# Finer-grained tail of each layer's expert phase (PSUM evacuation and output transposes) and of the final output store

A Trainium2 kernel in raw Bass, reviewed for correctness before it was run.

## The reference

~~~python
import math
import jax, jax.numpy as jnp
from jax import lax
import numpy as np
D_MODEL = 1024
BATCH = 1
SEQ = 256
DEPTH = 2
CHUNK = 64
Q_BLOCK = 128
HEAD_DIM = 64
FOX_HEADS = D_MODEL // (2 * HEAD_DIM)
FOX_WIDTH = FOX_HEADS * HEAD_DIM
DIFF_HEADS = D_MODEL // (4 * HEAD_DIM)
DIFF_V_DIM = 2 * HEAD_DIM
DIFF_QK_WIDTH = DIFF_HEADS * 2 * HEAD_DIM
DIFF_OUT = DIFF_HEADS * DIFF_V_DIM
SWA_Q_HEADS = D_MODEL // (2 * HEAD_DIM)
SWA_KV_HEADS = 2
SWA_GROUP = SWA_Q_HEADS // SWA_KV_HEADS
SWA_WINDOW = 128
SWA_CHUNKS = SWA_WINDOW // CHUNK
SWA_Q_WIDTH = SWA_Q_HEADS * HEAD_DIM
SWA_KV_WIDTH = SWA_KV_HEADS * HEAD_DIM
CHK_HEADS = D_MODEL // (2 * HEAD_DIM)
CHK_WIDTH = CHK_HEADS * HEAD_DIM
CHK_LEFT = 8
CHK_BAND = (CHK_LEFT + 1) * CHUNK
CHK_REL_CLIP = 256
EVEN_WIDTHS = (FOX_WIDTH, FOX_WIDTH, FOX_WIDTH, FOX_HEADS, DIFF_QK_WIDTH, DIFF_QK_WIDTH, DIFF_OUT)
EVEN_IN = 3 * FOX_WIDTH + FOX_HEADS + 2 * DIFF_QK_WIDTH + DIFF_OUT
EVEN_OUT = FOX_WIDTH + DIFF_OUT
ODD_WIDTHS = (SWA_Q_WIDTH, SWA_KV_WIDTH, SWA_KV_WIDTH, CHK_WIDTH, CHK_WIDTH, CHK_WIDTH)
ODD_IN = SWA_Q_WIDTH + 2 * SWA_KV_WIDTH + 3 * CHK_WIDTH
ODD_OUT = SWA_Q_WIDTH + CHK_WIDTH
T5_BUCKETS = 32
T5_MAX_DIST = 512
T5_HEADS = SWA_Q_HEADS
PEER_HEADS = 8
PEER_NKEYS = 128
PEER_EXPERTS = PEER_NKEYS * PEER_NKEYS
PEER_TOPK = 16
PEER_DQ = 256
PEER_TOK_BLOCK = 128
NORM_EPS = 1e-6
NEG_INF = -1e30
kernel_name = 'hybrid_chunk_causal_fox_diff_swa_chunked_peer'
def rmsnorm(x, g):
    xf = x.astype(jnp.float32)
    y = xf * lax.rsqrt(jnp.mean(xf * xf, axis=-1, keepdims=True) + NORM_EPS)
    return (y * g.astype(jnp.float32)).astype(x.dtype)
def split_cols(a, widths):
    outs, start = [], 0
    for w in widths:
        outs.append(a[..., start:start + w])
        start += w
    return outs
def t5_bucket(rel):
    nb = T5_BUCKETS // 2
    max_exact = nb // 2
    ret = jnp.where(rel > 0, nb, 0)
    n = jnp.abs(rel)
    nf = jnp.maximum(n, 1).astype(jnp.float32)
    large = max_exact + (jnp.log(nf / max_exact) / math.log(T5_MAX_DIST / max_exact)
                         * (nb - max_exact)).astype(jnp.int32)
    large = jnp.minimum(large, nb - 1)
    return ret + jnp.where(n < max_exact, n, large)
def even_mixer(h, w_in, w_out, f_bias, lam_vecs, subln_g, t5_table, layer_idx):
    b, s, _ = h.shape
    nqb = s // Q_BLOCK
    f32 = jnp.float32
    proj = jnp.einsum('bsd,de->bse', h, w_in)
    fq, fk, fv, fg, dq, dk, dv = split_cols(proj, EVEN_WIDTHS)
    fq = fq.reshape(b, s, FOX_HEADS, HEAD_DIM)
    fk = fk.reshape(b, s, FOX_HEADS, HEAD_DIM)
    fv = fv.reshape(b, s, FOX_HEADS, HEAD_DIM)
    log_f = jax.nn.log_sigmoid(fg.astype(f32) + f_bias.astype(f32))
    cum_f = jnp.cumsum(log_f, axis=1)
    cum_fk = cum_f.transpose(0, 2, 1)
    dq = dq.reshape(b, s, DIFF_HEADS, 2, HEAD_DIM)
    dk = dk.reshape(b, s, DIFF_HEADS, 2, HEAD_DIM)
    dv = dv.reshape(b, s, DIFF_HEADS, DIFF_V_DIM)
    lv = lam_vecs.astype(f32)
    lam_init = 0.8 - 0.6 * math.exp(-0.3 * layer_idx)
    lam = jnp.exp(jnp.sum(lv[0] * lv[1])) - jnp.exp(jnp.sum(lv[2] * lv[3])) + lam_init
    kpos = jnp.arange(s)
    kchunk = kpos // CHUNK
    t5_d = t5_table[:, :DIFF_HEADS].T.astype(f32)
    scale = HEAD_DIM ** -0.5
    def to_blocks(a):
        return jnp.moveaxis(a.reshape((b, nqb, Q_BLOCK) + a.shape[2:]), 1, 0)
    def block(args):
        fq_i, cf_i, dq_i, qpos = args
        sf = jnp.einsum('bqhd,bkhd->bhqk', fq_i, fk, preferred_element_type=f32) * scale
        sf = sf + cf_i.transpose(0, 2, 1)[..., None] - cum_fk[:, :, None, :]
        sf = jnp.where(kpos[None, :] <= qpos[:, None], sf, NEG_INF)
        pf = jax.nn.softmax(sf, axis=-1).astype(fv.dtype)
        of = jnp.einsum('bhqk,bkhd->bqhd', pf, fv)
        sd = jnp.einsum('bqhmd,bkhmd->bhmqk', dq_i, dk, preferred_element_type=f32) * scale
        sd = sd + t5_d[:, t5_bucket(kpos[None, :] - qpos[:, None])][None, :, None]
        sd = jnp.where(kchunk[None, :] <= (qpos // CHUNK)[:, None], sd, NEG_INF)
        pd = jax.nn.softmax(sd, axis=-1)
        pd = (pd[:, :, 0] - lam * pd[:, :, 1]).astype(dv.dtype)
        od = jnp.einsum('bhqk,bkhe->bqhe', pd, dv)
        od = rmsnorm(od, subln_g) * (1.0 - lam_init)
        return (of.reshape(b, Q_BLOCK, FOX_WIDTH), od.reshape(b, Q_BLOCK, DIFF_OUT).astype(of.dtype))
    qpos_blocks = kpos.reshape(nqb, Q_BLOCK)
    of, od = lax.map(block, (to_blocks(fq), to_blocks(cum_f), to_blocks(dq), qpos_blocks))
    of = jnp.moveaxis(of, 0, 1).reshape(b, s, FOX_WIDTH)
    od = jnp.moveaxis(od, 0, 1).reshape(b, s, DIFF_OUT)
    return jnp.einsum('bse,ed->bsd', jnp.concatenate([of, od], axis=-1), w_out)
def odd_mixer(h, w_in, w_out, sinks, rel_table, t5_table):
    b, s, _ = h.shape
    nc = s // CHUNK
    f32 = jnp.float32
    proj = jnp.einsum('bsd,de->bse', h, w_in)
    sq, sk, sv, cq, ck, cv = split_cols(proj, ODD_WIDTHS)
    scale = HEAD_DIM ** -0.5
    ci = jnp.arange(CHUNK)
    band = SWA_CHUNKS * CHUNK
    q = sq.reshape(b, nc, CHUNK, SWA_KV_HEADS, SWA_GROUP, HEAD_DIM)
    def band_gather(a):
        ap = jnp.pad(a, ((0, 0), ((SWA_CHUNKS - 1) * CHUNK, 0), (0, 0), (0, 0)))
        ap = ap.reshape(b, nc + SWA_CHUNKS - 1, CHUNK, SWA_KV_HEADS, HEAD_DIM)
        return jnp.concatenate([ap[:, j:j + nc] for j in range(SWA_CHUNKS)], axis=2)
    kb = band_gather(sk.reshape(b, s, SWA_KV_HEADS, HEAD_DIM))
    vb = band_gather(sv.reshape(b, s, SWA_KV_HEADS, HEAD_DIM))
    jpos = jnp.arange(band)
    rel = jpos[None, :] - (SWA_CHUNKS - 1) * CHUNK - ci[:, None]
    t5b = t5_table.astype(f32)[t5_bucket(rel)].transpose(2, 0, 1).reshape(SWA_KV_HEADS, SWA_GROUP, CHUNK, band)
    valid = (jnp.arange(nc)[:, None] * CHUNK - (SWA_CHUNKS - 1) * CHUNK + jpos[None, :]) >= 0
    sc = jnp.einsum('bcikgd,bcjkd->bkgcij', q, kb, preferred_element_type=f32) * scale
    sc = sc + t5b[:, :, None]
    sc = jnp.where(valid[:, None, :], sc, NEG_INF)
    sink = sinks.astype(f32).reshape(SWA_KV_HEADS, SWA_GROUP)[None, :, :, None, None, None]
    m = jnp.maximum(jnp.max(sc, axis=-1, keepdims=True), sink)
    e = jnp.exp(sc - m)
    p = e / (jnp.sum(e, axis=-1, keepdims=True) + jnp.exp(sink - m))
    oc = jnp.einsum('bkgcij,bcjkd->bcikgd', p.astype(sv.dtype), vb).reshape(b, s, SWA_Q_WIDTH)
    qd = jnp.moveaxis(cq.reshape(b, nc, CHUNK, CHK_HEADS, HEAD_DIM), 1, 0)
    pad = CHK_LEFT * CHUNK
    kp = jnp.pad(ck.reshape(b, s, CHK_HEADS, HEAD_DIM), ((0, 0), (pad, 0), (0, 0), (0, 0)))
    vp = jnp.pad(cv.reshape(b, s, CHK_HEADS, HEAD_DIM), ((0, 0), (pad, 0), (0, 0), (0, 0)))
    jb = jnp.arange(CHK_BAND)
    rel_d = pad + ci[:, None] - jb[None, :]
    bias_d = rel_table.astype(f32)[jnp.clip(rel_d, -CHK_REL_CLIP, CHK_REL_CLIP) + CHK_REL_CLIP].transpose(2, 0, 1)
    def chunk_step(args):
        q_c, c_idx = args
        k_c = lax.dynamic_slice_in_dim(kp, c_idx * CHUNK, CHK_BAND, axis=1)
        v_c = lax.dynamic_slice_in_dim(vp, c_idx * CHUNK, CHK_BAND, axis=1)
        s_c = jnp.einsum('bihd,bjhd->bhij', q_c, k_c, preferred_element_type=f32) * scale + bias_d
        s_c = jnp.where((c_idx * CHUNK - pad + jb) >= 0, s_c, NEG_INF)
        p_c = jax.nn.softmax(s_c, axis=-1).astype(v_c.dtype)
        return jnp.einsum('bhij,bjhd->bihd', p_c, v_c).reshape(b, CHUNK, CHK_WIDTH)
    od = lax.map(chunk_step, (qd, jnp.arange(nc)))
    od = jnp.moveaxis(od, 0, 1).reshape(b, s, CHK_WIDTH)
    return jnp.einsum('bse,ed->bsd', jnp.concatenate([oc, od], axis=-1), w_out)
def peer(h, w_q, sub_keys, u_tab, v_tab):
    b, s, d = h.shape
    t = b * s
    f32 = jnp.float32
    xt = h.reshape(t, d)
    q = jnp.einsum('td,de->te', xt, w_q).reshape(t, PEER_HEADS, 2, PEER_DQ // 2)
    sc = jnp.einsum('thpd,hpnd->thpn', q, sub_keys, preferred_element_type=f32)
    v1, i1 = lax.top_k(sc[:, :, 0], PEER_TOPK)
    v2, i2 = lax.top_k(sc[:, :, 1], PEER_TOPK)
    cand = (v1[..., :, None] + v2[..., None, :]).reshape(t, PEER_HEADS, PEER_TOPK * PEER_TOPK)
    cand_idx = (i1[..., :, None] * PEER_NKEYS + i2[..., None, :]).reshape(t, PEER_HEADS, PEER_TOPK * PEER_TOPK)
    top_v, top_pos = lax.top_k(cand, PEER_TOPK)
    eidx = jnp.take_along_axis(cand_idx, top_pos, axis=-1)
    gates = jax.nn.softmax(top_v, axis=-1)
    nb = t // PEER_TOK_BLOCK
    hk = PEER_HEADS * PEER_TOPK
    def blk(args):
        xb, ib, gb = args
        a = jnp.einsum('tkd,td->tk', u_tab[ib], xb, preferred_element_type=f32)
        a = jax.nn.gelu(a, approximate=False) * gb
        return jnp.einsum('tk,tkd->td', a.astype(xb.dtype), v_tab[ib])
    out = lax.map(blk, (xt.reshape(nb, PEER_TOK_BLOCK, d),
                        eidx.reshape(nb, PEER_TOK_BLOCK, hk),
                        gates.reshape(nb, PEER_TOK_BLOCK, hk)))
    return out.reshape(b, s, d)
def setup_inputs(seed: int = 0) -> dict:
    key = jax.random.key(seed)
    ks = jax.random.split(key, 24)
    n_even = (DEPTH + 1) // 2
    n_odd = DEPTH // 2
    f32 = jnp.float32
    def nrm(k, shape, sc):
        return jax.random.normal(k, shape, f32) * sc
    inv = D_MODEL ** -0.5
    return {
        'x': nrm(ks[0], (BATCH, SEQ, D_MODEL), 1.0),
        'c': nrm(ks[1], (BATCH, D_MODEL), 1.0),
        't5_bias': nrm(ks[2], (T5_BUCKETS, T5_HEADS), 0.5),
        'norm_mix': 1.0 + nrm(ks[3], (DEPTH, D_MODEL), 0.05),
        'norm_ffn': 1.0 + nrm(ks[4], (DEPTH, D_MODEL), 0.05),
        'w_mod': nrm(ks[5], (DEPTH, D_MODEL, 6 * D_MODEL), 0.5 * inv),
        'b_mod': nrm(ks[6], (DEPTH, 6 * D_MODEL), 0.02),
        'even_w_in': nrm(ks[7], (n_even, D_MODEL, EVEN_IN), inv),
        'even_w_out': nrm(ks[8], (n_even, EVEN_OUT, D_MODEL), EVEN_OUT ** -0.5),
        'fox_f_bias': 3.0 + nrm(ks[9], (n_even, FOX_HEADS), 0.5),
        'diff_lambda': nrm(ks[10], (n_even, 4, HEAD_DIM), 0.1),
        'diff_subln': 1.0 + nrm(ks[11], (n_even, DIFF_V_DIM), 0.05),
        'odd_w_in': nrm(ks[12], (n_odd, D_MODEL, ODD_IN), inv),
        'odd_w_out': nrm(ks[13], (n_odd, ODD_OUT, D_MODEL), ODD_OUT ** -0.5),
        'swa_sinks': nrm(ks[14], (n_odd, SWA_Q_HEADS), 0.5),
        'chunk_rel_bias': nrm(ks[15], (n_odd, 2 * CHK_REL_CLIP + 1, CHK_HEADS), 0.5),
        'peer_w_q': nrm(ks[16], (DEPTH, D_MODEL, PEER_HEADS * PEER_DQ), inv),
        'peer_sub_keys': nrm(ks[17], (DEPTH, PEER_HEADS, 2, PEER_NKEYS, PEER_DQ // 2), (PEER_DQ // 2) ** -0.5),
        'peer_u': nrm(ks[18], (DEPTH, PEER_EXPERTS, D_MODEL), inv),
        'peer_v': nrm(ks[19], (DEPTH, PEER_EXPERTS, D_MODEL), 0.25),
        'final_norm': 1.0 + nrm(ks[20], (D_MODEL,), 0.05),
    }
def reference(x, c, t5_bias, norm_mix, norm_ffn, w_mod, b_mod,
              even_w_in, even_w_out, fox_f_bias, diff_lambda, diff_subln,
              odd_w_in, odd_w_out, swa_sinks, chunk_rel_bias,
              peer_w_q, peer_sub_keys, peer_u, peer_v, final_norm):
    cs = jax.nn.silu(c)
    for l in range(DEPTH):
        mod = jnp.einsum('bd,de->be', cs, w_mod[l]) + b_mod[l]
        sh1, sc1, g1, sh2, sc2, g2 = jnp.split(mod, 6, axis=-1)
        h = rmsnorm(x, norm_mix[l]) * (1.0 + sc1[:, None]) + sh1[:, None]
        j = l // 2
        if l % 2 == 0:
            y = even_mixer(h, even_w_in[j], even_w_out[j], fox_f_bias[j], diff_lambda[j],
                           diff_subln[j], t5_bias, l)
        else:
            y = odd_mixer(h, odd_w_in[j], odd_w_out[j], swa_sinks[j], chunk_rel_bias[j], t5_bias)
        x = x + g1[:, None] * y
        h = rmsnorm(x, norm_ffn[l]) * (1.0 + sc2[:, None]) + sh2[:, None]
        x = x + g2[:, None] * peer(h, peer_w_q[l], peer_sub_keys[l], peer_u[l], peer_v[l])
    return rmsnorm(x, final_norm)
_drawn_inputs = setup_inputs
def setup_inputs(seed=0):
    import zlib
    import numpy as np
    out = dict(_drawn_inputs(seed))
    spreads = {}
    factors = {'norm_mix': 4.233,
     'norm_ffn': 4.187,
     'diff_lambda': 3.19,
     'diff_subln': 5.349,
     'swa_sinks': 64.0,
     'chunk_rel_bias': 3.287}
    for name, (base, spread) in spreads.items():
        noise = np.random.default_rng([zlib.crc32(name.encode()), seed]).standard_normal(out[name].shape)
        drawn = base * np.exp(spread * noise) if base else spread * noise
        out[name] = __import__('jax').numpy.asarray(drawn.astype(out[name].dtype))
    for name, factor in factors.items():
        out[name] = (out[name] * factor).astype(out[name].dtype)
    return out
~~~

## The kernel before

This version passed the check below.

Parts that the change does not touch are left out, as marked.

~~~python
import math
from contextlib import ExitStack
import numpy as np
import concourse.bass as bass
from concourse import mybir
ALU = mybir.AluOpType
ACT = mybir.ActivationFunctionType
F32 = mybir.dt.float32
F32R = mybir.dt.float32r
BF16 = mybir.dt.bfloat16
U32 = mybir.dt.uint32
AX_X = mybir.AxisListType.X
P = 128
D = 1024
KT = D // P
T = 256
TT = T // P
LAYERS = 2
HD = 64
CHUNK = 64
MAPS = 16
MAPW = 3 * P
PH = 8
TOPK = 16
NKEY = 128
NMOD = 6 * KT
NEG = -1e30
EPS = 1e-6
LAM_INIT = 0.8 - 0.6 * math.exp(-0.3 * 0)
RAWS = 4
SPLITS = 2
STAGES = 4
MODS = 3
FIRST_MODS = 11
LATE_MODS = 6
EARLY = 2 * KT
STREAM = 2 * NKEY
GROUPS = T // 4
GROUP_AT = 60
EXP_AT = 52
QUERY_SPLIT = (10, 12)
QUERY_STEPS = (38, 20)
MIXED_MODS = 16
MIX_STEP = 3
WQ_RING = 4
WIDE = 4
NCAND = WIDE * TOPK + (TOPK - WIDE) * 4
HALF = D // 2
QK_TILES = (16, 13)
V_WIDTHS = ((512, 512), (512, 128))
Q_TILES = (tuple(range(0, 4)) + tuple(range(8, 12)), tuple(range(0, 4)) + tuple(range(5, 9)))
GATE_COLS = 8
FOX_AT = 9
OUT_BY = ((4, 6, 7, 8), (6, 8, 10, 12))
LATE_BY = (0, 0, 1, 4, 7, 11, 15, 19, 23, 28, 32)
C_ID, C_ONE, C_IOTA = 0, P, 2 * P
C_END = 3 * P
def win_cols(l):
    return QK_TILES[l] * KT * P + sum(V_WIDTHS[l]) * KT + (GATE_COLS * KT if l == 0 else 0)
QK_AT = win_cols(0)
V_AT = QK_AT + 16 * T
BIAS_AT = (V_AT + TT * D, win_cols(1))
S_AT = 0
PT_AT = MAPS * MAPW
WOUT_AT = PT_AT + 4 * MAPW
WQ_AT = WOUT_AT + KT * D
QS_AT = QK_AT
KEYS_AT = QS_AT + 2 * 2 * T
OUT_AT = KEYS_AT
BIG = P * T
WIN_TILES = win_cols(1) // D
PIECE = D
OPEN_AT = 10
PLAIN_TILES = 2
Q_VAL, Q_IDX, Q_TOP, Q_POS, Q_REP, Q_CAND, Q_REP2 = 0, 512, 1024, 1280, 1536, 2048, 2560
Q_TMP, Q_IDF, Q_A, Q_B, Q_AF, Q_BF, Q_E, Q_G = 3072, 5120, 5632, 5888, 6144, 6400, 7168, 7424
Q_KEY = WOUT_AT
Q_HOT = WQ_AT
# ... lines 79 to 94 left out
OUT_HALVES = [(m, 0) for m in range(4)] + [(m, 1) for m in range(4)] + [(m, h) for m in range(4, KT) for h in range(2)]
# ... lines 96 to 119 left out
def build(nc, a, out):
    with ExitStack() as ctx:
        def sb(name, shape, dt=F32):
            return ctx.enter_context(nc.sbuf_tensor(name, shape, dt))
        def sem(name):
            return ctx.enter_context(nc.semaphore(name))
        big = sb("big", [P, BIG])
        raw = sb("raw", [P, RAWS, D])
        xT = raw[:, 0:2].rearrange("p a (k t) -> p (a k) t", t=T)
        hT = raw[:, 2:4].rearrange("p a (k t) -> p (a k) t", t=T)
        x_hi = sb("x_hi", [P, KT, T], F32R)
        x_lo = sb("x_lo", [P, KT, T], F32R)
# ... lines 132 to 150 left out
        bank = [ctx.enter_context(nc.psum_tensor(f"bank{i}", [P, 512], F32)) for i in range(8)]
# ... lines 152 to 189 left out
        x_store = nc.dram_tensor("x_store", (P, KT * T), F32, kind="Internal").ap()
        s_store = nc.dram_tensor("s_store", (NKEY, P, T), F32, kind="Internal").ap()
        gates = big[:].rearrange("p (j t) -> p j t", j=NKEY)
        yt = big[:, OUT_AT:OUT_AT + TT * D].rearrange("p (t n) -> p t n", t=TT)
        cum, negcum, softp, minz = (work[0:8, n, :] for n in range(4))
        def narrow_half(l, q):
# ... lines 196 to 233 left out
        c_in = sem("c_in")
        out_done = sem("out_done")
        win_in = [sem(f"win_in{n}") for n in range(7)]
        bias_in = sem("bias_in")
# ... lines 238 to 256 left out
        names = ("mod_tile", "qk_act", "qk_dve",
                 "map_ps", "map_max", "neg_ready", "exp_done", "prob_ready", "pt_ps", "pt_copied", "av_ps", "av_copied",
                 "x_mixed",
                 "q_ps", "q_copied", "key_ps", "key_copied", "sel_ready", "pick_copied",
                 "hot_ready", "hot_used", "g_copied", "hi_done", "lo_done", "w_used",
                 "s_gelu", "a_ready", "ah_done", "al_done",
                 "e_copied", "eT_ps", "x_done")
        s = [{n: sem(f"{n}_{l}") for n in names} for l in range(LAYERS)]
        for n in ("oh_done", "ol_done", "o_used", "yh_done", "yl_done", "xh_done", "xl_done", "gate_max", "gate_exp", "pick_ready", "pick_ps"):
# ... lines 266 to 270 left out
        mod_kept = sem("mod_kept")
        norm_names = ("sq_ready", "ss_ps", "rec_ready", "root_ready", "rms_ready", "rms_ps", "hat_ready", "h_ready")
        norms = {n: sem(n) for n in norm_names}
        QK_UNITS = [QK_TILES[l] + 2 * TT + (1 if l == 0 else 0) for l in range(LAYERS)]
        def gate_units(l):
# ... lines 276 to 281 left out
        def _(sp):
# ... lines 283 to 296 left out
            for l in range(LAYERS):
# ... lines 298 to 314 left out
                sp.wait_ge(x_stored, 16 * (l + 1))
                sp.wait_ge(norms["hat_ready"], KT * (2 * l + 2))
                for r in range(2):
                    load_u(r, r)
# ... lines 319 to 339 left out
                sp.wait_ge(s[l]["hot_used"], GROUPS)
                for r in range(STAGES):
                    fetch(r, r, 0, False)
                if l == 0:
                    for r in range(2):
                        load_mod1(MIXED_MODS + r, (MIXED_MODS + r) % 2)
                for n in range(NKEY, NKEY + 8):
                    sp.wait_ge(s[l]["lo_done"], 2 * n - 6)
                    load_v(n - NKEY, n % 4)
                    if n < NKEY + 6:
                        spill(n - 6, (n - 6) % 4)
                    if n >= NKEY + 3:
                        fetch(n - NKEY + 1, (n + 1) % 4, 1 if n < NKEY + 7 else 2)
                def down_loads(j, i, r, fetches=True):
                    sp.wait_ge(s[l]["lo_done"], STREAM - 6 + 2 * j)
                    load_v(j, r)
                    if fetches:
                        fetch(j + 1, (r + 1) % 4, i + (1 if r == 3 else 0))
                if l == 0:
                    with sp.Fori(1, NKEY // 8 - 1) as i:
                        for r in range(8):
                            down_loads(8 * i + r, 2 * i + r // 4, r % 4)
                            if r % 4 == 2:
                                sp.wait_ge(s[1]["mod_tile"], 2 * i + r // 4 + MIXED_MODS - 1)
                                load_mod1(2 * i + r // 4 + MIXED_MODS, r // 4)
                    for r in range(8):
                        down_loads(NKEY - 8 + r, NKEY // 4 - 2 + r // 4, r % 4, r < 7)
                        if r % 4 == 2:
                            sp.wait_ge(s[1]["mod_tile"], NMOD - 3 + r // 4)
                            load_mod1(NMOD - 2 + r // 4, r // 4)
                else:
                    with sp.Fori(2, NKEY // 4 - 1) as i:
                        for r in range(4):
                            down_loads(4 * i + r, i, r)
                    for r in range(4):
                        down_loads(NKEY - 4 + r, NKEY // 4 - 1, r, r < 3)
                sp.wait_ge(s[l]["lo_done"], 2 * STREAM)
                sp.dma_start(raw[:, 0:2].rearrange("p a n -> p (a n)"), x_store).then_inc(x_back, 16)
            sp.wait_ge(norms["hat_ready"], 5 * KT)
            sp.dma_start(out.rearrange("(k p) t -> p k t", p=P), hT[:]).then_inc(out_done, 16)
            sp.wait_ge(out_done, 16)
        @block.gpsimd
        def _(pool):
            for l in range(LAYERS):
                w = a[f"w_in{l}"]
                q4 = [(4 * D * n, min(4 * D * (n + 1), QK_TILES[l] * D)) for n in range(4)]
                at = QK_TILES[l] * D
                v0, v1 = at + KT * V_WIDTHS[l][0], at + KT * sum(V_WIDTHS[l])
                spans = list(enumerate(q4 + [(at, v0), (v0, v1)]))
                if l == 0:
                    spans = [(6, (v1, v1 + GATE_COLS * KT))] + spans
                nb = (5, MAPS)[l] * MAPW
                if l == 0:
                    for n, (b, e) in spans:
                        if n == 0:
                            pool.wait_ge(s[0]["mod_tile"], OPEN_AT)
                            pool.dma_start(big[:, 0:2 * D], w[:, 0:2 * D]).then_inc(win_in[6], 16)
                            pool.wait_ge(s[0]["mod_tile"], EARLY - 1)
                            b = 2 * D
                        if n == 1:
                            pool.wait_ge(s[0]["mod_tile"], EARLY)
                        pool.dma_start(big[:, b:e], w[:, b:e]).then_inc(win_in[n], 16)
                    pool.dma_start(big[:, BIAS_AT[0]:BIAS_AT[0] + nb], a["bias0"]).then_inc(bias_in, 16)
                else:
                    for n, (b, e) in spans:
                        for c in range(b, e, PIECE):
                            pool.wait_ge(s[0]["a_ready"], (c + PIECE) // T)
                            pool.dma_start(big[:, c:c + PIECE], w[:, c:c + PIECE]).then_inc(win_in[n], 16)
                    for c in range(0, nb, PIECE):
                        at = BIAS_AT[1] + c
                        pool.wait_ge(s[0]["a_ready"], (at + PIECE) // T)
                        pool.dma_start(big[:, at:at + PIECE], a["bias1"][:, c:c + PIECE]).then_inc(bias_in, 16)
                if l == 0:
                    pool.wait_ge(s[0]["qk_ps"], QK_UNITS[0])
                else:
                    pool.wait_ge(s[1]["wt_used"], 2 * WIN_TILES)
                pool.dma_start(big[:, WOUT_AT:WOUT_AT + KT * D], a["w_out"][l]).then_inc(wout_in, 16)
                for h in range(PH):
                    if h == 1:
# ... lines 419 to 429 left out
        def _(pe):
# ... lines 431 to 435 left out
            def squares(i, k):
                pe.wait_ge(norms["sq_ready"], KT * i + k + 1)
                for t in range(TT):
                    last = mm(bank[7 if i % 2 else 0][:, t:t + 1], work[:, k % 4, t * P:(t + 1) * P], ones[:, 0:1], k == 0 and t == 0, k == KT - 1, True)
                last.then_inc(norms["ss_ps"], 1)
            def spread(i):
                pe.wait_ge(norms["rms_ready"], i + 1)
                for t in range(TT):
                    last = mm(bank[6 if i % 2 else 3][:, t * P:(t + 1) * P], n_root[:, t:t + 1].to_broadcast([P, P]), ident)
                last.then_inc(norms["rms_ps"], 1)
            def project_split():
                def open_half(w, h):
# ... lines 448 to 461 left out
                for m in range(PLAIN_TILES):
                    for k in range(KT):
                        if m == 0:
                            pe.wait_ge(norms["h_ready"], KT * 2 + k + 1)
                        last = mm(bank[m][:, 0:T], w_qk(1, m, k), hT[:, k, :], k == 0, k == KT - 1)
                        if k % 4 == 3:
                            last.then_inc(s[1]["wt_used"], 1)
# ... lines 469 to 497 left out
            def project(l):
                for u in range(QK_UNITS[l]):
# ... lines 500 to 506 left out
                    if m < 0:
                        pe.wait_ge(win_in[6], 32)
                        for k in range(KT):
                            pe.wait_ge(norms["h_ready"], KT * 2 * l + k + 1)
                            last = mm(o[0:GATE_COLS, 0:T], w_gate(k), hT[:, k, :], k == 0, k == KT - 1)
                    elif n < 0:
                        if m % 4 == 0 and m or m == 2:
                            pe.wait_ge(win_in[m // 4], loads_in(l, min(4, QK_TILES[l] - m) * D))
                        for k in range(KT):
                            if u == 0:
                                pe.wait_ge(norms["h_ready"], KT * 2 * l + k + 1)
                            last = mm(o[:, 0:T], w_qk(l, m, k), hT[:, k, :], k == 0, k == KT - 1)
                    else:
                        part, t = n // TT, n % TT
                        pe.wait_ge(win_in[4 + part], loads_in(l, KT * V_WIDTHS[l][part]))
                        for k in range(KT):
                            last = mm(o[:, 0:V_WIDTHS[l][part]], hT[:, k, t * P:(t + 1) * P], w_v(l, part, k), k == 0, k == KT - 1)
                    last.then_inc(s[l]["qk_ps"], 1)
                    if l == 0 and u == FOX_AT - 1:
# ... lines 526 to 617 left out
            def queries(l):
# ... lines 619 to 628 left out
                for h in range(PH):
                    pe.wait_ge(wq_in[h % WQ_RING], 16 * (PH // WQ_RING * l + h // WQ_RING + 1))
                    for side in range(2):
# ... lines 632 to 648 left out
                        for k in range(KT):
                            if u == 0:
                                pe.wait_ge(norms["h_ready"], KT * (2 * l + 1) + k + 1)
                            last = mm(bank[u % 4][:, 0:T], wq[:, h % WQ_RING, side, k, :], hT[:, k, :], k == 0, k == KT - 1)
                        last.then_inc(s[l]["q_ps"], 1)
                    if h:
# ... lines 655 to 668 left out
            def experts(l):
                def up(n, r, wait=True):
# ... lines 671 to 673 left out
                    for h in range(2):
                        pe.wait_ge(s[l]["hi_done"], 2 * n + h + 1)
                        pe.wait_ge(s[l]["lo_done"], 2 * n + h + 1)
                        for k in range(h * KT // 2, (h + 1) * KT // 2):
# ... lines 678 to 680 left out
                            last = mm(o, lo[:, r, c], x_hi[:, k, :], False, k == KT - 1)
                        last.then_inc(s[l]["w_used"], 1)
                def group(g, b, wait=True):
                    if wait:
# ... lines 685 to 689 left out
                def down(j, r, first=False, end=False):
                    pe.wait_ge(s[l]["ah_done"], j + 1)
                    pe.wait_ge(s[l]["al_done"], j + 1)
                    for h in range(2):
                        pe.wait_ge(s[l]["hi_done"], STREAM + 2 * j + h + 1)
                        pe.wait_ge(s[l]["lo_done"], STREAM + 2 * j + h + 1)
                        c = slice(h * HALF, (h + 1) * HALF)
                        for t in range(TT):
                            o, tok = bank[2 * t + h][:, :], slice(t * P, (t + 1) * P)
                            mm(o, a_hi[:, r, tok], hi[:, r, c], first, False, True)
                            mm(o, a_hi[:, r, tok], lo[:, r, c], False, False, True)
                            last = mm(o, a_lo[:, r, tok], hi[:, r, c], False, end, True)
                        last.then_inc(s[l]["w_used"], 1)
                pe.wait_ge(s[l]["xh_done"], 2 * (l + 1))
                pe.wait_ge(s[l]["xl_done"], 2 * (l + 1))
                up(0, 0, False)
                up(1, 1, False)
                with pe.Fori(1, GROUP_AT // 2 - 1) as i:
                    for r in range(2):
                        up(2 * i + r, r)
                picks(l)
                for r in range(2):
                    up(GROUP_AT - 2 + r, r)
                for r in range(4):
                    up(GROUP_AT + r, r % 2)
                    group(r, r, False)
                with pe.Fori(1, GROUPS // 4) as i:
                    for r in range(4):
                        up(GROUP_AT + 4 * i + r, r % 2)
                        group(4 * i + r, r)
                with pe.Fori((GROUP_AT + GROUPS) // 2, NKEY // 2) as i:
                    for r in range(2):
                        up(2 * i + r, r)
                pe.wait_ge(s[l]["g_copied"], GROUPS)
                down(0, 0, first=True)
                with pe.Fori(0, NKEY // 2 - 1) as i:
                    for r in range(2):
                        down(2 * i + 1 + r, 1 - r)
                down(NKEY - 1, 1, end=True)
            def expert_out(l):
                pe.wait_ge(s[l]["e_copied"], 4)
                for m in range(KT):
                    for t in range(TT):
                        c = (m % 2) * T + t * P
                        last = nc.tensor.transpose(bank[4 + m // 2][:, c:c + P], yt[:, t, m * P:(m + 1) * P], ident)
                    if m % 2:
                        last.then_inc(s[l]["eT_ps"], 1)
            pe.wait_ge(const_in, 16)
            pe.wait_ge(silu_ready, 1)
            for k in range(KT):
                last = mm(bank[1 + k // 4][:, (k % 4) * P:(k % 4 + 1) * P], silu8[:, k:k + 1].to_broadcast([P, P]), ident)
                if k % 4 == 3:
                    last.then_inc(c_ps, 1)
            for l in range(LAYERS):
                if l == 1:
                    warm(2, 1)
                for k in range(KT):
                    squares(2 * l, k)
                if l == 1:
                    warm(2, 3)
                spread(2 * l)
                if l == 0:
                    for n in range(EARLY // 2, EARLY):
                        pe.wait_ge(s[0]["mod_tile"], n)
                        warm(4, 2)
                else:
                    warm(2, 1)
                if l == 0:
                    project(0)
                else:
                    project_split()
                attend(l)
                mixer_out(l)
                queries(l)
                experts(l)
                expert_out(l)
            for k in range(KT):
                squares(4, k)
            spread(4)
        @block.scalar
        def _(act):
# ... lines 771 to 776 left out
            def split_out(l, q):
# ... lines 778 to 784 left out
                elif l:
                    act.wait_ge(s[1]["wt_used"], 2 * WIN_TILES)
                f(hi[:, q % 4 // 2, (q % 2) * HALF:(q % 2 + 1) * HALF], narrow_half(l, q), ACT.Copy).then_inc(s[l]["oh_done"], 1)
            def upper_y(l, n):
                lo, hi = ((0, 4), (4, 6), (6, 8))[n]
                if l == 0 and n:
                    act.wait_ge(s[0]["mix_ready"], n)
                else:
                    act.wait_ge(s[l]["av_copied"], hi)
                f(x_hi[:, lo:hi], hT[:, lo:hi], ACT.Copy).then_inc(s[l]["yh_done"], 1)
            def norm(i, out_halves=()):
                if i == 0:
                    act.wait_ge(x_in, 16)
                for k in range(KT):
# ... lines 799 to 802 left out
                    if i or k >= 4:
                        act.wait_ge(norms["ss_ps"], KT * i + k - 3 if k >= 4 else KT * i)
                    f(work[:, k % 4, :], xT[:, k, :], ACT.Square).then_inc(norms["sq_ready"], 1)
                act.wait_ge(norms["rec_ready"], i + 1)
                f(n_root, n_rec, ACT.Sqrt).then_inc(norms["root_ready"], 1)
                if out_halves:
                    for half in range(2):
                        split_out(i // 2, query_half(2, half))
                for k in range(KT):
                    act.wait_ge(norms["hat_ready"], KT * i + k + 1)
                    if i < 4:
                        shift = mod[i // 2][:, 3 * (i % 2) * KT + k:3 * (i % 2) * KT + k + 1]
                        f(hT[:, k, :], hT[:, k, :], ACT.Identity, bias=shift).then_inc(norms["h_ready"], 1)
            def split_in(w, h):
                if h == 0 and w < QK_TILES[1] and (w % 4 == 0 or w == PLAIN_TILES):
# ... lines 818 to 822 left out
                if w >= PLAIN_TILES + 2:
                    act.wait_ge(s[1]["wt_used"], 2 * (w - 2) + h + 1)
                f(hi[:, w % 2, h * HALF:(h + 1) * HALF], big[:, w * D + h * HALF:w * D + (h + 1) * HALF], ACT.Copy).then_inc(s[1]["wh_done"], 1)
            def project_split():
                act.wait_ge(norms["h_ready"], KT * 3)
                for n in range(2):
                    c = slice(n * KT // 2, (n + 1) * KT // 2)
                    f(x_hi[:, c], hT[:, c], ACT.Copy).then_inc(s[1]["ph_done"], 1)
                for w in range(WIN_TILES):
                    ahead = PLAIN_TILES <= w < WIN_TILES - 2
# ... lines 833 to 842 left out
            def keep(l, u):
# ... lines 844 to 854 left out
                    elif n < 0:
                        ins = f(qk[:, m, :], bank[u % 4][:, 0:T], ACT.Copy, scale=HD ** -0.5 if m in Q_TILES[l] else 1.0)
                    else:
                        part, t = n // TT, n % TT
                        w = V_WIDTHS[l][part]
                        ins = f(vv[:, t, part * 512:part * 512 + w], bank[u % 4][:, 0:w], ACT.Copy)
                    ins.then_inc(s[l]["qk_act"], 1)
            def exps(l, g):
# ... lines 863 to 871 left out
            def attend(l):
                prods = value_products(l)
                done = 0
                for g in range(6):
                    if g < 4:
                        exps(l, g)
                    if g >= 2:
                        ready = len([1 for v in prods if v[0] < 4 * (g - 1)])
                        for n in range(done, ready):
                            act.wait_ge(s[l]["pt_ps"], n + 1)
                            if n >= 4:
                                act.wait_ge(s[l]["av_ps"], prods[n - 4][3] + 1)
                            f(pT[:, n % 4, :], bank[4 + n % 2][:, 0:MAPW], ACT.Copy).then_inc(s[l]["pt_copied"], 1)
                            if n in OUT_BY[l]:
                                split_out(l, OUT_BY[l].index(n))
# ... lines 887 to 889 left out
            for l in range(LAYERS):
                if l == 0:
                    act.wait_ge(c_in, 16)
                    f(silu8, c8, ACT.Exp, scale=-1.0).then_inc(silu_e, 1)
                    act.wait_ge(c_ps, 1)
                    f(c_all[:, 0:512], bank[1][:, :], ACT.Copy).then_inc(c_ready, 1)
                if l == 1:
                    for w in range(PLAIN_TILES, PLAIN_TILES + 2):
# ... lines 898 to 907 left out
                if l == 0:
                    for k in range(KT // 2):
                        act.wait_ge(s[0]["av_copied"], KT // 2 + k + 1)
                        f(big[:, k * T:(k + 1) * T], hT[:, 4 + k, :], ACT.Square).then_inc(s[0]["sub_sq"], 1)
                    split_out(0, 4)
                    act.wait_ge(s[0]["sub_rec"], 1)
# ... lines 914 to 920 left out
                norm(2 * l + 1, tuple(range(8, len(OUT_HALVES))))
                act.wait_ge(norms["h_ready"], KT * (2 * l + 2))
                for n in range(2):
                    c = slice(n * KT // 2, (n + 1) * KT // 2)
                    f(x_hi[:, c], hT[:, c], ACT.Copy).then_inc(s[l]["xh_done"], 1)
                for half in range(2):
                    split_out(l, query_half(3, half))
                def split(n, r, h, round_, wait=True):
                    act.wait_ge(raw_in[r], 16 * (round_ + 1) + 16 * l * (STREAM // RAWS))
                    if wait:
                        act.wait_ge(s[l]["w_used"], 2 * n + h - 3)
                    c = slice(h * HALF, (h + 1) * HALF)
                    f(hi[:, r % 2, c], raw[:, r, c], ACT.Copy).then_inc(s[l]["hi_done"], 1)
                def gelu(n, r, round_, wait=True):
                    act.wait_ge(s[l]["w_used"], 2 * n + 2)
                    if wait:
                        act.wait_ge(s_out[r], 16 * round_ + 16 * l * (NKEY // STAGES))
# ... lines 938 to 947 left out
                def copy_gates(g, b):
                    act.wait_ge(s[l]["hot_used"], g + 1)
                    dst = gates[:, :, bass.ds(4 * g, 4)]
                    f(dst, bank[b][:, :].rearrange("p (t j) -> p j t", t=4), ACT.Copy).then_inc(s[l]["g_copied"], 1)
                def split_a(j, r, b, wait=True):
                    act.wait_ge(s[l]["a_ready"], j + 1)
                    if wait:
                        act.wait_ge(s[l]["w_used"], STREAM + 2 * j - 2)
                    f(a_hi[:, r % 2, :], back[:, b, :], ACT.Copy).then_inc(s[l]["ah_done"], 1)
                def copy_keys(h):
                    act.wait_ge(s[l]["key_ps"], h + 1)
                    f(q_key[:, h].rearrange("p s t n -> p (s t n)"), bank[6 + h % 2][:, :], ACT.Copy).then_inc(s[l]["key_copied"], 1)
                for h in range(PH):
                    for side in range(2):
# ... lines 962 to 970 left out
                            act.wait_ge(s[l]["o_used"], out_count(l, query_half(u, 1)))
                        else:
                            act.wait_ge(s[l]["q_ps"], query_tiles(l, u))
                        if h >= 2:
                            act.wait_ge(s[l]["key_ps"], h - 1)
                        f(qs[:, h % 2, side, :], bank[u % 4][:, 0:T], ACT.Copy).then_inc(s[l]["q_copied"], 1)
                        if ahead:
                            split_out(l, query_half(u + 2, 1))
                        if u >= 14:
                            split(u - 14, u - 14, 1, 0, False)
                    if h:
                        copy_keys(h - 1)
                copy_keys(PH - 1)
                for n in range(4):
                    up_step(n, n, 0, False)
                up_steps(4, EXP_AT)
                act.wait_ge(s[l]["gate_max"], l + 1)
                f(q_e[:], q_e[:], ACT.Exp).then_inc(s[l]["gate_exp"], 1)
                up_steps(EXP_AT, GROUP_AT)
                act.wait_ge(s[l]["pick_copied"], 2)
                with act.Fori(0, GROUPS // 4) as i:
                    for r in range(4):
                        up_step(GROUP_AT + 4 * i + r, r, i + GROUP_AT // 4)
                        copy_gates(4 * i + r, r)
                for r in range(4):
                    up_step(NKEY - 4 + r, r, NKEY // 4 - 1)
                    if r >= 2:
                        split_a(r - 2, r, r - 2, False)
                def down_step(j, r, round_):
                    nr, nround = (r + 2) % 4, round_ + (r + 2) // 4 + NKEY // 4
                    for h in range(2):
                        split(NKEY + 2 + j, nr, h, nround)
                    split_a(j + 2, r, nr)
                with act.Fori(0, NKEY // 4 - 1) as i:
                    for r in range(4):
                        down_step(4 * i + r, r, i)
                for r in range(2):
                    down_step(NKEY - 4 + r, r, NKEY // 4 - 1)
                for n in range(0, 4, 2):
                    act.wait_ge(s[l]["w_used"], 2 * STREAM)
                    f(yt[:, n // 2, 0:512], bank[n][:, :], ACT.Copy).then_inc(s[l]["e_copied"], 1)
            norm(4)
        @block.vector
        def _(dve):
            steps = [0]
            def link(ins):
                steps[0] += 1
                ins.then_inc(dve_step, 1)
                dve.wait_ge(dve_step, steps[0])
            v = nc.vector
            def root(y, m, t):
                link(v.scalar_tensor_tensor(out=t, in0=y, scalar=-0.5, in1=y, op0=ALU.mult, op1=ALU.mult))
                link(v.tensor_tensor(t, t, m, ALU.mult))
                return v.scalar_tensor_tensor(out=y, in0=t, scalar=1.5, in1=y, op0=ALU.add, op1=ALU.mult)
            def norm_root(i):
                dve.wait_ge(norms["ss_ps"], KT * (i + 1))
                link(v.tensor_scalar(n_mean, bank[7 if i % 2 else 0][:, 0:TT], 1.0 / D, EPS, ALU.mult, ALU.add))
                v.reciprocal(n_rec, n_mean).then_inc(norms["rec_ready"], 1)
                dve.wait_ge(norms["root_ready"], i + 1)
                root(n_root, n_mean, n_tmp).then_inc(norms["rms_ready"], 1)
            def norm_scale(i):
                dve.wait_ge(norms["rms_ps"], i + 1)
                for k in range(KT):
                    g = gain(4) if i == 4 else amp[i // 2][i % 2]
                    v.scalar_tensor_tensor(out=hT[:, k, :], in0=xT[:, k, :], scalar=g[:, k:k + 1], in1=bank[6 if i % 2 else 3][:, 0:T],
                                           op0=ALU.mult, op1=ALU.mult).then_inc(norms["hat_ready"], 1)
            def modulate(l, lo, hi):
                for n in range(lo, hi):
                    r = mod_slot(n)
                    dve.wait_ge(wm_in[mod_sem(n)], 16 * mod_loads(n))
                    v.tensor_tensor_reduce(first_mods[r], first_mods[r], c_all[:], 1.0, 0.0, ALU.mult, ALU.add,
                                           mod[l][:, n:n + 1]).then_inc(s[l]["mod_tile"], 1)
            def finish_modulation(l, lo, hi, norms):
                dve.wait_ge(s[l]["mod_tile"], hi)
                link(v.tensor_tensor(mod[l][:, lo:hi], mod[l][:, lo:hi], b_mod(l)[:, lo:hi], ALU.add))
                for n in norms:
                    link(v.scalar_tensor_tensor(out=amp[l][n], in0=mod[l][:, (3 * n + 1) * KT:(3 * n + 2) * KT], scalar=1.0,
                                                in1=gain(2 * n + l), op0=ALU.add, op1=ALU.mult))
            def fox_map(h):
# ... lines 1050 to 1078 left out
            def project_split():
                for n in range(2):
                    c = slice(n * KT // 2, (n + 1) * KT // 2)
                    dve.wait_ge(s[1]["ph_done"], n + 1)
                    v.tensor_tensor(x_lo[:, c], hT[:, c], x_hi[:, c].bitcast(F32), ALU.subtract).then_inc(s[1]["pl_done"], 1)
                for w in range(WIN_TILES):
                    ahead = PLAIN_TILES <= w < WIN_TILES - 2
# ... lines 1086 to 1149 left out
            def lower_y(l, n):
                dve.wait_ge(s[l]["yh_done"], 3 * l + n + 1)
                k = slice(*((0, 4), (4, 6), (6, 8))[n])
                v.tensor_tensor(x_lo[:, k], hT[:, k], x_hi[:, k].bitcast(F32), ALU.subtract).then_inc(s[l]["yl_done"], 1)
            def heads_out(l, g):
                lo, hi = [len({p[3] for p in value_products(l) if p[0] < 4 * n}) for n in (g, g + 1)]
                for tile in range(lo, hi):
                    dve.wait_ge(s[l]["av_ps"], tile + 1)
                    v.tensor_copy(hT[:, tile, :], bank[6 + tile % 2][:, 0:T]).then_inc(s[l]["av_copied"], 1)
                    if 2 + l <= tile < 6 + l:
                        lower_out(l, tile - 2 - l)
# ... lines 1161 to 1178 left out
            def sub_norm():
# ... lines 1180 to 1188 left out
                for n in range(2):
                    o = hT[:, 4 + 2 * n:6 + 2 * n, :].rearrange("p k t -> p (k t)")
                    v.scalar_tensor_tensor(out=o, in0=o, scalar=subln_s, in1=bank[5 + n][:, :], op0=ALU.mult, op1=ALU.mult)\
                        .then_inc(s[0]["mix_ready"], 1)
# ... lines 1193 to 1390 left out
            for l in range(LAYERS):
# ... lines 1392 to 1410 left out
                    ins.then_inc(lam_s, 1)
                    dve.wait_ge(lam_e, 1)
                    link(v.tensor_tensor(lam[:, 6:7], lam[:, 3:4], lam[:, 2:3], ALU.subtract))
                    v.tensor_scalar(lam[:, 7:8], lam[:, 6:7], -LAM_INIT, None, ALU.add)
                    link(v.tensor_scalar(subln_s, subln, 1.0 - LAM_INIT, None, ALU.mult))
                if l == 0:
                    project(0)
                else:
                    project_split()
                if l == 0:
                    finish_modulation(0, EARLY, NMOD, (1,))
                attend(l)
                if l == 0:
                    sub_norm()
                for n in range(1, 3):
                    lower_y(l, n)
                for q in range(4 + 3 * (1 - l), 8):
                    lower_out(l, q)
                for m in range(KT):
                    for q in ((), (8,), (9,), (10,), (11, 12, 13), (14, 15), (), ())[m]:
                        lower_out(l, q)
                    dve.wait_ge(s[l]["o_used"], out_count(l, OUT_HALVES.index((m, 1))))
                    v.scalar_tensor_tensor(out=xT[:, m, :], in0=bank[m % 4][:, 0:T], scalar=mod[l][:, 2 * KT + m:2 * KT + m + 1],
                                           in1=xT[:, m, :], op0=ALU.mult, op1=ALU.add).then_inc(s[l]["x_mixed"], 1)
                norm_root(2 * l + 1)
                norm_scale(2 * l + 1)
                for half in range(2):
                    lower_out(l, query_half(2, half))
                for n in range(2):
                    c = slice(n * KT // 2, (n + 1) * KT // 2)
                    dve.wait_ge(s[l]["xh_done"], 2 * l + n + 1)
                    v.tensor_tensor(x_lo[:, c], hT[:, c], x_hi[:, c].bitcast(F32), ALU.subtract).then_inc(s[l]["xl_done"], 1)
                for half in range(2):
                    lower_out(l, query_half(3, half))
                experts(l)
                if l == 0:
                    dve.wait_ge(mod_kept, NMOD - MIXED_MODS)
                    finish_modulation(1, 0, NMOD, (0, 1))
                for n in range(1, 4, 2):
                    dve.wait_ge(s[l]["w_used"], 2 * STREAM)
                    v.tensor_copy(yt[:, n // 2, 512:1024], bank[n][:, :]).then_inc(s[l]["e_copied"], 1)
                dve.wait_ge(x_back, 16 * (l + 1))
                for m in range(KT):
                    dve.wait_ge(s[l]["eT_ps"], m // 2 + 1)
                    c = (m % 2) * T
                    v.scalar_tensor_tensor(out=xT[:, m, :], in0=bank[4 + m // 2][:, c:c + T], scalar=mod[l][:, 5 * KT + m:5 * KT + m + 1],
                                           in1=xT[:, m, :], op0=ALU.mult, op1=ALU.add).then_inc(s[l]["x_done"], 1)
            norm_root(4)
            norm_scale(4)
def t5_bucket(rel):
    n = np.abs(rel)
    nf = np.maximum(n, 1).astype(np.float32)
    large = 8 + (np.log(nf / np.float32(8)) / np.float32(math.log(512 / 8)) * np.float32(8)).astype(np.int32)
    return np.where(rel > 0, 16, 0) + np.where(n < 8, n, np.minimum(large, 15))
def map_layout(full, seen):
    full = np.where(seen, full, np.float32(NEG))
    return np.concatenate([full[:P, :P], full[P:, :]], axis=1)
def tiles_of(w, cols):
    return w[:, cols].reshape(KT, P, len(cols) // P, P).transpose(1, 2, 0, 3).reshape(P, -1)
def moving_of(w, cols):
    return w[:, cols].reshape(KT, P, len(cols)).transpose(1, 0, 2).reshape(P, -1)
def by_partition(v):
    return v.reshape(-1, P).T
def kernel(**inputs):
    import concourse.bacc as bacc
    from concourse.bass_utils import run_bass_kernel_spmd
    i = {k: np.asarray(v) for k, v in inputs.items()}
    r = np.arange
    q, k = r(T)[:, None], r(T)[None, :]
    qc, kc = q // CHUNK, k // CHUNK
    arrays = {}
    arrays["x"] = i["x"][0].T.reshape(KT, P, T).transpose(1, 0, 2).reshape(P, -1)
    consts = np.zeros((P, C_END), np.float32)
    consts[:, C_ID:C_ID + P] = np.eye(P)
    consts[:, C_ONE:C_ONE + P] = 1.0
    consts[:, C_IOTA:C_IOTA + P] = r(P)
    arrays["consts"] = consts
    par = np.zeros((P, 408), np.float32)
    for l in range(LAYERS):
# ... lines 1490 to 1526 left out
    args = {n[3:]: nc.dram_tensor(n, x.shape, mybir.dt.from_np(x.dtype), kind="ExternalInput").ap() for n, x in arrays.items()}
    out = nc.dram_tensor("out_yT", (D, T), F32, kind="ExternalOutput").ap()
# ... lines 1529 to 1532 left out
~~~

## The change

The change shortens the serial tail after the down-projection stream. ScalarE now evacuates token tile 0 and VectorE token tile 1, each starting on the lower 512 columns once the first half of the last down step has finished. TensorE begins transposing the lower feature blocks after the first pair of copies, without waiting for all four. The final result is stored in four two-block DMAs, each issued as soon as its blocks of the last norm are ready.

~~~diff
--- before.py
+++ after.py
@@ -374,11 +374,12 @@
                     for r in range(4):
                         down_loads(NKEY - 4 + r, NKEY // 4 - 1, r, r < 3)
                 sp.wait_ge(s[l]["lo_done"], 2 * STREAM)
                 sp.dma_start(raw[:, 0:2].rearrange("p a n -> p (a n)"), x_store).then_inc(x_back, 16)
-            sp.wait_ge(norms["hat_ready"], 5 * KT)
-            sp.dma_start(out.rearrange("(k p) t -> p k t", p=P), hT[:]).then_inc(out_done, 16)
-            sp.wait_ge(out_done, 16)
+            for k in range(0, KT, 2):
+                sp.wait_ge(norms["hat_ready"], 4 * KT + k + 2)
+                sp.dma_start(out.rearrange("(k p) t -> p k t", p=P)[:, k:k + 2], hT[:, k:k + 2]).then_inc(out_done, 16)
+            sp.wait_ge(out_done, 16 * KT // 2)
         @block.gpsimd
         def _(pool):
             for l in range(LAYERS):
                 w = a[f"w_in{l}"]
@@ -726,10 +727,11 @@
                     for r in range(2):
                         down(2 * i + 1 + r, 1 - r)
                 down(NKEY - 1, 1, end=True)
             def expert_out(l):
-                pe.wait_ge(s[l]["e_copied"], 4)
                 for m in range(KT):
+                    if m % 4 == 0:
+                        pe.wait_ge(s[l]["e_copied"], 2 + m // 2)
                     for t in range(TT):
                         c = (m % 2) * T + t * P
                         last = nc.tensor.transpose(bank[4 + m // 2][:, c:c + P], yt[:, t, m * P:(m + 1) * P], ident)
                     if m % 2:
@@ -1005,11 +1007,11 @@
                     for r in range(4):
                         down_step(4 * i + r, r, i)
                 for r in range(2):
                     down_step(NKEY - 4 + r, r, NKEY // 4 - 1)
-                for n in range(0, 4, 2):
-                    act.wait_ge(s[l]["w_used"], 2 * STREAM)
-                    f(yt[:, n // 2, 0:512], bank[n][:, :], ACT.Copy).then_inc(s[l]["e_copied"], 1)
+                for n in range(2):
+                    act.wait_ge(s[l]["w_used"], 2 * STREAM - 1 + n)
+                    f(yt[:, 0, n * 512:(n + 1) * 512], bank[n][:, :], ACT.Copy).then_inc(s[l]["e_copied"], 1)
             norm(4)
         @block.vector
         def _(dve):
             steps = [0]
@@ -1445,11 +1447,11 @@
                 experts(l)
                 if l == 0:
                     dve.wait_ge(mod_kept, NMOD - MIXED_MODS)
                     finish_modulation(1, 0, NMOD, (0, 1))
-                for n in range(1, 4, 2):
-                    dve.wait_ge(s[l]["w_used"], 2 * STREAM)
-                    v.tensor_copy(yt[:, n // 2, 512:1024], bank[n][:, :]).then_inc(s[l]["e_copied"], 1)
+                for n in range(2):
+                    dve.wait_ge(s[l]["w_used"], 2 * STREAM - 1 + n)
+                    v.tensor_copy(yt[:, 1, n * 512:(n + 1) * 512], bank[2 + n][:, :]).then_inc(s[l]["e_copied"], 1)
                 dve.wait_ge(x_back, 16 * (l + 1))
                 for m in range(KT):
                     dve.wait_ge(s[l]["eT_ps"], m // 2 + 1)
                     c = (m % 2) * T
~~~

## The check

The check is the build for the chip, then a run in the instruction-level simulator with its race detector on. The run must end, and the outputs must be finite and agree with the reference within bounds. The ways it can end:

A. it passes
B. a data race: two accesses to the same memory (SBUF, PSUM or DRAM) that nothing orders, a PSUM bank conflict among them
C. a semaphore race: a wait that different increments can meet, or an increment or clear that is not ordered with a wait and can change what the wait sees
D. deadlock or hang: instructions wait on each other for ever, whether the build finds the cycle, the simulator stops, or the run times out
E. NaN or inf turns up in an output or on the way
F. wrong values: finite, but they differ from the reference by more than the check allows
G. a read of memory that was never written or still holds another tile's data, or an access out of bounds
H. the build refuses the kernel: no space, an operand or instruction that the hardware rules do not allow, or a check of the builder such as low-precision accumulation
I. the chip stops the program with an error

## The review, before the run

**PSUM evacuation, safe.** `down` puts token tile t and half h in `bank[2 * t + h]` and increments `w_used` once per half. `up` contributes 2*128 = 256 = STREAM increments and `down` another 256, so the total is 512 = 2*STREAM.
- At 511 the h=0 half of `down(NKEY - 1, 1, end=True)` is complete, so banks 0 and 2 are final. At 512 banks 1 and 3 are final.
- ScalarE reads banks 0 and 1 into `yt[:, 0, ...]`; VectorE reads `bank[2 + n]` into `yt[:, 1, ...]`. Mapping and waits agree.
- While PE writes banks 1 and 3 at h=1, the readers are on 0 and 2, so no bank is shared.

**`yt` over the gates, safe.** `OUT_AT` is 24640 + 1024 = 25664, so `yt` covers columns 25664 to 27711, which are gate rows 100 to 108. The last `down` waits for `ah_done` and `al_done` at 128, behind the last `a_ready`. All gate reads therefore precede `w_used` 511. The layer 1 weight and bias prefetch ends at 18432 + 6144 = 24576, below `yt`.

**Transposes against the copies, doubtful.** `expert_out` now does `pe.wait_ge(s[l]["e_copied"], 2 + m // 2)` at m=0 and m=4, giving thresholds 2 and 4.
- Blocks m=0..3 read `yt[:, t, 0:512]` for both t. They need ScalarE's n=0 copy and VectorE's n=0 copy.
- `e_copied` is one counter raised by two engines: twice by ScalarE, twice by VectorE. The four increments are A0, A1, V0, V1.
- Only A0 before A1 and V0 before V1 are ordered. The value 2 can be {A0, V0}, {A0, A1} or {V0, V1}.
- A1 waits for `w_used` 512 and V0 for 511, but no line makes A1 follow V0. ScalarE may finish both copies while VectorE is delayed.
- VectorE has a concrete reason to be late in layer 0. It runs `dve.wait_ge(mod_kept, NMOD - MIXED_MODS)` and the chained `finish_modulation(1, 0, NMOD, (0, 1))` before its first copy.
- With {A0, A1}, PE transposes `yt[:, 1, 0:512]` before VectorE has written it and picks up old gate data.

Even if the simulated timing gives A0 and V0 first, A1 and V1 are unordered with the wait at 2. The old wait for 4 needed every increment, so its order did not matter. Two semaphores, one per engine, would close this. The wait for 4 at m=4 is still sound.

**Bank reuse after the transposes, safe.** Transposes go to banks 4 to 7, drained during the up phase. The next `squares` writes bank 0 only after PE has passed the wait for 4.

**Residual update, safe in itself.** `eT_ps` is still raised at each odd m, and VectorE waits for `m // 2 + 1`, so bank `4 + m // 2` holds both blocks. Its correctness inherits the `yt` ordering.

**Final store, safe.** Norms 0 to 3 raise `hat_ready` 4*KT = 32 times. The waits are 34, 36, 38 and 40, which cover `hT[:, k:k + 2]` exactly. VectorE, the only incrementer, writes later blocks that the DMA in flight does not read, and `norm(4)` on ScalarE does not alter `hT` at i=4. Four DMAs give `out_done` = 64, and `16 * KT // 2` is 64. That is the full sum, so the completion order of the DMAs is irrelevant. Source and destination slices have equal shapes.

**Deadlock, shapes, numerics.** All thresholds are reachable and no new cycle appears: the copies' own waits are only on `w_used`, which PE raises before `expert_out`. Copies remain 128x512 fp32. No arithmetic changes.

**Least trust:** the wait for `e_copied` at 2. A detector that examines semaphores should object that different increments can satisfy it. One that examines only memory ordering would report the `yt` read against VectorE's write.

Chances: A 6%, B 17%, C 72%, D 1%, E 0.5%, F 2%, G 1%, H 0.4%, I 0.1%.

Forecast: C

## The result

The version failed with a semaphore race.

~~~text
SemaphoreRace: DVE (I-9412) increments semaphore 182:e_copied_0 from 2 to 3 and is not ordered after PE (I-3313)'s wait for it >= 2, which can be met by Activation (I-6506) (incremented it to 2) and also by this update: on hardware the wait may pass after either.
~~~

## The repair

A later version passed the same check. Against the failing version:

~~~diff
--- before.py
+++ after.py
@@ -254,19 +254,19 @@
         lam_e = sem("lam_e")
         lam_s = sem("lam_s")
         ident_ready = sem("ident_ready")
         names = ("mod_tile", "qk_act", "qk_dve",
                  "map_ps", "map_max", "neg_ready", "exp_done", "prob_ready", "pt_ps", "pt_copied", "av_ps", "av_copied",
                  "x_mixed",
                  "q_ps", "q_copied", "key_ps", "key_copied", "sel_ready", "pick_copied",
                  "hot_ready", "hot_used", "g_copied", "hi_done", "lo_done", "w_used",
                  "s_gelu", "a_ready", "ah_done", "al_done",
-                 "e_copied", "eT_ps", "x_done")
+                 "e_act", "e_dve", "eT_ps", "x_done")
         s = [{n: sem(f"{n}_{l}") for n in names} for l in range(LAYERS)]
         for n in ("oh_done", "ol_done", "o_used", "yh_done", "yl_done", "xh_done", "xl_done", "gate_max", "gate_exp", "pick_ready", "pick_ps"):
             s[0][n] = s[1][n] = sem(n)
         for n in ("cum_ready", "fox_ps", "fox_map", "sub_sq", "sub_ps", "sub_rec", "sub_root", "sub_y", "sub_wide", "mix_ready", "qk_ps"):
             s[0][n] = sem(n)
         for n in ("ph_done", "pl_done", "wh_done", "wl_done", "wt_used"):
             s[1][n] = sem(n)
         mod_kept = sem("mod_kept")
         norm_names = ("sq_ready", "ss_ps", "rec_ready", "root_ready", "rms_ready", "rms_ps", "hat_ready", "h_ready")
@@ -724,19 +724,20 @@
                 pe.wait_ge(s[l]["g_copied"], GROUPS)
                 down(0, 0, first=True)
                 with pe.Fori(0, NKEY // 2 - 1) as i:
                     for r in range(2):
                         down(2 * i + 1 + r, 1 - r)
                 down(NKEY - 1, 1, end=True)
             def expert_out(l):
                 for m in range(KT):
                     if m % 4 == 0:
-                        pe.wait_ge(s[l]["e_copied"], 2 + m // 2)
+                        pe.wait_ge(s[l]["e_act"], 1 + m // 4)
+                        pe.wait_ge(s[l]["e_dve"], 1 + m // 4)
                     for t in range(TT):
                         c = (m % 2) * T + t * P
                         last = nc.tensor.transpose(bank[4 + m // 2][:, c:c + P], yt[:, t, m * P:(m + 1) * P], ident)
                     if m % 2:
                         last.then_inc(s[l]["eT_ps"], 1)
             pe.wait_ge(const_in, 16)
             pe.wait_ge(silu_ready, 1)
             for k in range(KT):
                 last = mm(bank[1 + k // 4][:, (k % 4) * P:(k % 4 + 1) * P], silu8[:, k:k + 1].to_broadcast([P, P]), ident)
@@ -1004,19 +1005,19 @@
                         split(NKEY + 2 + j, nr, h, nround)
                     split_a(j + 2, r, nr)
                 with act.Fori(0, NKEY // 4 - 1) as i:
                     for r in range(4):
                         down_step(4 * i + r, r, i)
                 for r in range(2):
                     down_step(NKEY - 4 + r, r, NKEY // 4 - 1)
                 for n in range(2):
                     act.wait_ge(s[l]["w_used"], 2 * STREAM - 1 + n)
-                    f(yt[:, 0, n * 512:(n + 1) * 512], bank[n][:, :], ACT.Copy).then_inc(s[l]["e_copied"], 1)
+                    f(yt[:, 0, n * 512:(n + 1) * 512], bank[n][:, :], ACT.Copy).then_inc(s[l]["e_act"], 1)
             norm(4)
         @block.vector
         def _(dve):
             steps = [0]
             def link(ins):
                 steps[0] += 1
                 ins.then_inc(dve_step, 1)
                 dve.wait_ge(dve_step, steps[0])
             v = nc.vector
@@ -1444,19 +1445,19 @@
                     v.tensor_tensor(x_lo[:, c], hT[:, c], x_hi[:, c].bitcast(F32), ALU.subtract).then_inc(s[l]["xl_done"], 1)
                 for half in range(2):
                     lower_out(l, query_half(3, half))
                 experts(l)
                 if l == 0:
                     dve.wait_ge(mod_kept, NMOD - MIXED_MODS)
                     finish_modulation(1, 0, NMOD, (0, 1))
                 for n in range(2):
                     dve.wait_ge(s[l]["w_used"], 2 * STREAM - 1 + n)
-                    v.tensor_copy(yt[:, 1, n * 512:(n + 1) * 512], bank[2 + n][:, :]).then_inc(s[l]["e_copied"], 1)
+                    v.tensor_copy(yt[:, 1, n * 512:(n + 1) * 512], bank[2 + n][:, :]).then_inc(s[l]["e_dve"], 1)
                 dve.wait_ge(x_back, 16 * (l + 1))
                 for m in range(KT):
                     dve.wait_ge(s[l]["eT_ps"], m // 2 + 1)
                     c = (m % 2) * T
                     v.scalar_tensor_tensor(out=xT[:, m, :], in0=bank[4 + m // 2][:, c:c + T], scalar=mod[l][:, 5 * KT + m:5 * KT + m + 1],
                                            in1=xT[:, m, :], op0=ALU.mult, op1=ALU.add).then_inc(s[l]["x_done"], 1)
             norm_root(4)
             norm_scale(4)
 def t5_bucket(rel):
~~~

## Why

**The fault.** One counter, `e_copied`, is raised by two engines, and TensorE now waits for a partial value of it. In `expert_out` the wait is `pe.wait_ge(s[l]["e_copied"], 2 + m // 2)` when `m % 4 == 0`, so the thresholds are 2 at m=0 and 4 at m=4.

ScalarE raises the counter twice, after `f(yt[:, 0, n * 512:(n + 1) * 512], bank[n][:, :], ACT.Copy)`. Call these increments A0 and A1. VectorE raises it twice, after `v.tensor_copy(yt[:, 1, n * 512:(n + 1) * 512], bank[2 + n][:, :])`. Call these V0 and V1.

Blocks m=0 to 3 read columns 0 to 511 of both token tiles, so the wait at m=0 is meant to stand for A0 and V0.

Program order gives only A0 before A1 and V0 before V1. A1 needs `w_used` at 512 and V0 needs 511, but nothing makes A1 follow V0, or V1 follow A0. The value 2 can therefore mean {A0, V0}, {A0, A1} or {V0, V1}.

**How the message arises.** The tool names `e_copied_0`, so this is layer 0. In the simulated run Activation raised the counter to 2 and DVE then raised it from 2 to 3. That DVE increment is not ordered after TensorE's wait for 2, because no semaphore leads from the wait to the DVE copy. On hardware the DVE increment could be one of the two that satisfy the wait.

Two histories fit the message. If Activation's increment was A0 following V0, the DVE increment is V1. If it was A1 following A0, the DVE increment is V0. The message does not say which.

In the second history VectorE had not yet signalled its first copy when the wait for 2 could pass. VectorE's `dve.wait_ge(mod_kept, NMOD - MIXED_MODS)` and `finish_modulation(1, 0, NMOD, (0, 1))` stand before its copies in layer 0, so lateness there is plausible. The evidence does not settle whether it happened.

The earlier wait for 4 was sound because 4 is the whole count: every increment had to arrive, so their order did not matter. Lowering the threshold without splitting the counter removed that property. Layer 1 runs the same lines on `e_copied_1`. The tool stopped at layer 0, so no report on layer 1 is shown.

**The repair.** It replaces `e_copied` with `e_act`, raised only by ScalarE, and `e_dve`, raised only by VectorE. TensorE waits `1 + m // 4` on each: 1 and 1 at m=0, 2 and 2 at m=4.

Each counter now has a single raiser whose increments come in program order. `e_act` at 1 can only mean A0, and `e_dve` at 1 can only mean V0. At m=0 exactly the two needed copies are guaranteed, and at m=4 all four are.

This is a cure and not merely a way to quiet the check, because the data dependency itself is now enforced. The early start of the transposes is kept.

**Not involved.** The repair leaves the four-part output store, its `hat_ready` waits and `16 * KT // 2` untouched. It also leaves the `w_used` thresholds `2 * STREAM - 1 + n` and the new assignment of token tiles to engines. The repaired version passes with all of these in place.

## On a chip

It can do harm on a chip: if both ScalarE copies finish before VectorE's first, TensorE can pass the wait for 2 and transpose `yt[:, 1, 0:512]` before VectorE has written it, so that old contents of `big` enter the residual without an error. This rests on the code and on the Trainium skill's page "Trainium Architecture — The Big Picture", by which engines run in parallel and are ordered only through semaphores. How often the timing would go that way on a chip is not run.

## The review in hindsight

The forecast C was right, and the cause named is the one reported. The deciding step was to list the four increments and ask which pairs could make up the threshold: "The value 2 can be {A0, V0}, {A0, A1} or {V0, V1}."

It also noted that a favourable order in the simulation would not help, since "A1 and V1 are unordered with the wait at 2". The tool's message is of that form: an increment past 2 that is not ordered after the wait. The suggested remedy, "Two semaphores, one per engine, would close this", is what the repair does.

The parts it marked safe, among them the final store, the `w_used` thresholds and the bank mapping, stand unchanged in the version that passes.

## What to carry to other kernels

When a wait on a semaphore raised by several engines is lowered from the full count to a partial one, list which sets of increments can reach the new value. A wait for the whole count does not depend on the order of the increments, as long as no further increment can come before the wait has passed. Where every increment adds 1, as here, a partial count names particular producers only if the increments meant are ordered before all the others. Give each producing engine its own semaphore and wait on each, as the repaired version does. The Trainium skill's page "DMA: Bandwidth & Descriptors" gives the same rule for transfers: with two in flight on one semaphore, the later one's early increments can fill the count that was meant for the earlier one.
